# A change to a kernel

A Trainium2 kernel in raw Bass. Each change is traced through the code before it is run; then its result is given, and at the end why.

## The inputs

From the reference program:

~~~python
D_MODEL = 1024
BATCH = 1
SEQ = 1024
DEPTH = 2
N_HEADS_A = 8
HEAD_DIM = 64
WIDTH_A = N_HEADS_A * HEAD_DIM
N_IDX_HEADS = 8
IDX_DIM = 32
TOPK_MAX = 256
Q_BLOCK = 128
IDX_SCALE = (N_IDX_HEADS ** -0.5) * (IDX_DIM ** -0.5)
N_GROUPS_B = 8
GROUP_DIM_B = 64
WIDTH_B = N_GROUPS_B * GROUP_DIM_B
CHUNK = 128
IN_SPLITS = (WIDTH_A, HEAD_DIM, HEAD_DIM, N_IDX_HEADS * IDX_DIM, IDX_DIM, N_IDX_HEADS, WIDTH_B, WIDTH_B)
IN_WIDTH = WIDTH_A + 2 * HEAD_DIM + N_IDX_HEADS * IDX_DIM + IDX_DIM + N_IDX_HEADS + 2 * WIDTH_B
CONV_WIDTH = 31
D_FF = 4 * D_MODEL
ROPE_THETA = 10000.0
EPS = 1e-6
N_EVEN = (DEPTH + 1) // 2
N_ODD = DEPTH // 2
kernel_name = "hybrid_dsa_gmlp_conformer_block"
_drawn_inputs = setup_inputs
def setup_inputs(seed: int = 0) -> dict:
    key = jax.random.key(seed)
    ks = jax.random.split(key, 24)
    f32 = jnp.float32
    nrm = lambda k, shape, scale: jax.random.normal(k, shape, f32) * scale
    gain = lambda k, shape: 1.0 + 0.05 * jax.random.normal(k, shape, f32)
    x = jax.random.normal(ks[0], (BATCH, SEQ, D_MODEL), f32)
    offs = jax.random.randint(ks[1], (BATCH, 1), 0, 1024, dtype=jnp.int32)
    positions = (offs + jnp.arange(SEQ, dtype=jnp.int32)[None, :]).astype(jnp.int32)
    return {
        "x": x,
        "positions": positions,
        "ev_g_norm": gain(ks[2], (N_EVEN, D_MODEL)),
        "ev_w_in": nrm(ks[3], (N_EVEN, D_MODEL, IN_WIDTH), D_MODEL ** -0.5),
        "ev_g_q": gain(ks[4], (N_EVEN, HEAD_DIM)),
        "ev_g_k": gain(ks[5], (N_EVEN, HEAD_DIM)),
        "ev_g_kidx": gain(ks[6], (N_EVEN, IDX_DIM)),
        "ev_g_vb": gain(ks[7], (N_EVEN, WIDTH_B)),
        "ev_w_s": nrm(ks[8], (N_EVEN, N_GROUPS_B, CHUNK, CHUNK), 0.5 * CHUNK ** -0.5),
        "ev_b_s": 1.0 + nrm(ks[9], (N_EVEN, N_GROUPS_B, CHUNK), 0.05),
        "ev_w_out": nrm(ks[10], (N_EVEN, WIDTH_A + WIDTH_B, D_MODEL), (WIDTH_A + WIDTH_B) ** -0.5),
        "od_g_norm": gain(ks[11], (N_ODD, D_MODEL)),
        "od_w_pw1": nrm(ks[12], (N_ODD, D_MODEL, 2 * D_MODEL), D_MODEL ** -0.5),
        "od_w_dw": nrm(ks[13], (N_ODD, CONV_WIDTH, D_MODEL), CONV_WIDTH ** -0.5),
        "od_b_dw": nrm(ks[14], (N_ODD, D_MODEL), 0.01),
        "od_g_conv": gain(ks[15], (N_ODD, D_MODEL)),
        "od_w_pw2": nrm(ks[16], (N_ODD, D_MODEL, D_MODEL), D_MODEL ** -0.5),
        "ff_g_norm": gain(ks[17], (DEPTH, D_MODEL)),
        "ff_w1": nrm(ks[18], (DEPTH, D_MODEL, D_FF), D_MODEL ** -0.5),
        "ff_w2": nrm(ks[19], (DEPTH, D_FF, D_MODEL), 0.5 * D_FF ** -0.5),
    }
def setup_inputs(seed=0):
    import zlib
    import numpy as np
    out = dict(_drawn_inputs(seed))
    spreads = {}
    factors = {'ev_g_q': 8.0,
     'ev_g_k': 8.0,
     'ev_g_kidx': 5.064,
     'ev_g_vb': 7.143,
     'od_b_dw': 6.855,
     'ev_b_s': 4.107,
     'od_g_norm': 3.249,
     'od_g_conv': 3.043}
    for name, (base, spread) in spreads.items():
        noise = np.random.default_rng([zlib.crc32(name.encode()), seed]).standard_normal(out[name].shape)
        drawn = base * np.exp(spread * noise) if base else spread * noise
        out[name] = __import__('jax').numpy.asarray(drawn.astype(out[name].dtype))
    for name, factor in factors.items():
        out[name] = (out[name] * factor).astype(out[name].dtype)
    return out
~~~

## The kernel

This version passes the check below. Parts that the changes do not touch are left out, as marked.

~~~python
from contextlib import ExitStack
import numpy as np
import concourse.bass as bass
from concourse import mybir
ALU = mybir.AluOpType
ACT = mybir.ActivationFunctionType
F32 = mybir.dt.float32
F32R = mybir.dt.float32r
I32 = mybir.dt.int32
AX_X = mybir.AxisListType.X
P = 128
SEQ = 1024
D = 1024
KT = D // P
HALF = 512
HT = HALF // P
HEADS, HD = 8, 64
# ... lines 18 to 20 left out
GROUPS, GD = 8, 64
# ... lines 22 to 25 left out
KH = HD // 2 + ID // 2
C0 = 424
CHUNK_COLS = [C0, 512, 512, 512]
KV, QC, UC, VC = range(4)
NSTEP = 32
NEG = -1e30
TAKEN = -3e38
# ... lines 33 to 38 stand in the diff
          ("pw2", 0, PW2, 8), ("ff1", 0, FF1, 64), ("pw2", 1, PW2, 8), ("ff1", 1, FF1, 64)]
FIRST = {}
_n = 0
for _name, _half, _block, _count in STAGES:
    FIRST[_name, _half] = _n
# ... lines 44 to 53 stand in the diff
assert sum(TOPK_PLAN.values()) + len(TOPK_BESIDE) == LEFT_OUT
TOPK_ALONE = (30, 31)
# ... lines 56 to 69 stand in the diff
    found = [(k, 0, "k", t) for (at, k), t in KEYS_TURN.items() if at == s]
    found += [(k, 1, "qi", t) for (at, k), t in QI_TURN.items() if at == s]
    found += [(KT - 1 - (plan - 1 - n) * KT // plan, 2, "logit", first + n) for n in range(plan)]
    return sorted(found, key=lambda e: e[:2])
def planned_logits(s):
    return [n for _, _, kind, n in events(s) if kind == "logit"]
def transposition_groups():
    groups = []
    for s in range(NSTEP):
        for _, _, kind, t in events(s):
            if kind != "logit":
# ... lines 81 to 95 stand in the diff
CATS = [n for key, n in TR.items() if key[0] == "cat"]
LOGITS = [0, 0, 0]
for _t in range(2, 8):
    LOGITS.append(LOGITS[-1] + IH * ((_t + 4) // 4))
# ... lines 100 to 116 left out
def flat(buf, part, k):
    return buf[:, k, :] if part is None else buf[:, part, k, :]
def build(nc, x_t, positions, inv_freq, weights, gains, g_head, g_vb, w_s, b_s, w_dw, out_t):
    with ExitStack() as ctx:
        base = (nc.sbuf_base + 31) // 32 * 32
        def put(name, at, shape, dt=F32):
            size = int(np.prod(shape[1:])) * 4
            return nc.alloc_sbuf_tensor_at(name, shape, dt, offset=base + at), at + size
        KB = 1024
# ... lines 126 to 128 left out
        raw, _ = put("raw", 96 * KB, [P, 2, KT, P])
# ... lines 130 to 142 left out
        for half in range(2):
            odd_k, at_ki = put(f"odd_k_stack{half}", 126 * KB + half * 8 * KB, [P, 4, HD], F32R)
            odd_ki, _ = put(f"odd_ki_stack{half}", at_ki, [P, 3, ID], F32R)
            odd_stacks.append((odd_k, odd_ki))
        gh, a = put("gh", a, [P, HD + 2 * KH])
# ... lines 148 to 152 left out
        q_tok, _ = put("q_tok", 120 * KB, [P, 8, HEADS, HD])
        x_in, _ = put("x_in", 120 * KB, [P, KT, HALF])
        s_buf, a = put("s_buf", 0, [P, 2, SEQ])
        p_buf, a = put("p_buf", a, [P, 2, SEQ])
        pt_buf, a = put("pt_buf", a, [P, 2, SEQ])
        q_t0, a = put("q_t0", a, [P, HEADS, P], F32R)
        q_stack, a = put("q_stack", a, [P, HEADS, 2, HD], F32R)
        assert a <= 32 * KB
        k_t, a = put("k_t", 136 * KB, [P, SEQ], F32R)
        k_lo_t, a = put("k_lo_t", a, [P, SEQ], F32R)
        v_tok, a = put("v_tok", a, [P, 8, HD])
        score = [None, None]
        for t in range(2, 8):
            s, a = put(f"score{t}", a, [P, P * (t + 1)])
            score.append(s)
        early, _ = put("early", a, [P, 2, KT, P])
# ... lines 169 to 175 left out
        ones, a = put("ones", a, [P, P])
        tri, a = put("tri", a, [P, P])
        gain, a = put("gain", a, [P, 6, KT])
# ... lines 179 to 186 stand in the diff
        qi_t = [qi_t0, qi_t1]
        qi_stack, a = put("qi_stack", a, [P, IH, 3, ID], F32R)
        ki_t, a = put("ki_t", a, [P, SEQ], F32R)
# ... lines 190 to 195 left out
        mask2, _ = put("mask2", a, [P, 3 * P])
# ... lines 197 to 208 left out
        def yflat(k, at):
            return y_buf[:, k, bass.ds(at, HALF)]
        def gflat(g, k):
            return gain[:, g, bass.ds(k, 1)]
        psum = nc.alloc_psum_tensor("psum", [P, 8, HALF], F32)
        pos_f = small[:, 0:8]
        r_tok = small[:, 8:16]
# ... lines 216 to 222 stand in the diff
        r_k = pool_var[:, 4:8].rearrange("p (a b) -> p a b", a=2)
        r_v = pool_var[:, 8:10]
        w_idx = [small[:, 80 + 8 * n:88 + 8 * n] for n in range(4)]
        r_q = small[:, 112:176].rearrange("p (t h) -> p t h", t=8)
        x_slot = [[x_in[:, k] for k in range(KT)],
# ... lines 228 to 233 left out
        early_in = [sem("early_in0"), sem("early_in1")]
# ... lines 235 to 242 left out
        landed = [sem("landed0"), sem("landed1")]
        hi_up = sem("hi_up")
        first_lo = sem("first_lo")
        second_lo = sem("second_lo")
        lo_up = sem("lo_up")
# ... lines 248 to 250 left out
        prep_sum = sem("prep_sum")
# ... lines 252 to 260 left out
        tr_up = sem("tr_up")
# ... lines 262 to 269 left out
        qk_masked = sem("qk_masked")
        tri_made = sem("tri_made")
        exp_up = sem("exp_up")
        pv_up = sem("pv_up")
# ... lines 274 to 306 left out
                   ("pw1", 1): (hid_buf, None), ("pw2", 0): (h_buf, hid_buf), ("ff1", 0): (hid_buf, h_buf),
                   ("pw2", 1): (hid_buf, h_buf), ("ff1", 1): (h_buf, hid_buf)}
        def name_of(stage, half):
# ... lines 310 to 319 stand in the diff
            def unit(w, block_index, slot):
                sp.wait_ge(lo_up, w - 1)
                sp.dma_start(raw[:, slot], weights[block_index]).then_inc(landed[slot], 16)
            def x_tile(half, k):
                if half and k == 0:
                    sp.wait_ge(prep_lo, KT)
                    sp.wait_ge(prep_sq, KT)
                sp.dma_start(x_slot[half][k], x_t[k, :, half * HALF:(half + 1) * HALF]).then_inc(x_in_full[k], 16)
            sp.dma_start(raw[:, 0], weights[0]).then_inc(landed[0], 16)
            sp.dma_start(raw[:, 1], weights[1]).then_inc(landed[1], 16)
            x_tile(0, 0)
            for w in range(2, 4):
                sp.dma_start(early[:, w - 2], weights[w]).then_inc(early_in[w - 2], 16)
            for k in range(1, KT):
                x_tile(0, k)
            sp.dma_start(inv_f[:], inv_freq).then_inc(rope_in, 16)
# ... lines 336 to 350 stand in the diff
                for r in range(2):
                    unit(16 + 2 * i + r, 2 * i + r, r)
            with sp.Fori(2, 8) as i:
                for r in range(2):
                    unit(16 + 2 * i + r, 2 * i + r, r)
            def stream(first, first_block, start, count):
                with sp.Fori(start // 2, count // 2) as i:
                    for r in range(2):
                        unit(32 + first + 2 * i + r, first_block + 2 * i + r, r)
            for name, half, first_block, count in STAGES:
                first = FIRST[name, half]
                if (name, half) == ("wout", 0):
                    stream(first, first_block, 0, 4)
                    sp.wait_ge(z_read, NSTEP)
                    sp.wait_ge(spat_used, 8)
                    sp.wait_ge(q_done, 8)
                    sp.wait_ge(logit_used, LOGITS[8])
                    sp.wait_ge(tr_read, TR["q", 0, 0])
                    sp.dma_start(xt0[:], x_t[:, :, 0:HALF].rearrange("k p n -> p k n")).then_inc(x_full, 16)
                    stream(first, first_block, 4, count)
                    continue
                if (name, half) == ("wout", 1):
                    stream(first, first_block, 0, 4)
                    sp.wait_ge(q_split, 8)
                    sp.dma_start(xt1[:], x_t[:, :, HALF:SEQ].rearrange("k p n -> p k n")).then_inc(x_full, 16)
# ... lines 376 to 378 left out
                if (name, half) == ("pw2", 1):
                    sp.wait_ge(unit_read, FIRST["ff1", 0] + 64)
                    sp.dma_start(out_t[:, :, 0:HALF].rearrange("k p n -> p k n"), xt0[:]).then_inc(out_sem, 16)
            for k in range(KT):
                sp.wait_ge(unit_read, NUNIT - KT + 1 + k)
                sp.dma_start(out_t[k, :, HALF:SEQ], xt1[:, k]).then_inc(out_sem, 16)
            sp.wait_ge(out_sem, 16 * (1 + KT))
        @block.tensor
        def _(pe):
# ... lines 388 to 391 left out
            def sums_by_token(sums, bank=7):
                for j in range(HT):
                    mm = nc.tensor.matmul(psum[:, bank, j:j + 1], sums[:, j * P:(j + 1) * P], ones[:, 0:1],
                                          start=True, stop=True)
                mm.then_inc(stat_up, 1)
            def broadcast_rms():
                mm = nc.tensor.matmul(psum[:, 7, :], ones[:], diag, start=True, stop=True)
                mm.then_inc(stat_bc, 1)
            def transpose_group(key, parts):
# ... lines 401 to 409 left out
                tr.then_inc(tr_up, 1)
            pe.wait_ge(consts_up, CONSTS)
            def project(s):
# ... lines 413 to 415 left out
                before = user_of_bank_before(s)
                if before is not None:
                    pe.wait_ge(z_read, before + 1)
                if bank_of(s) == 2 and half:
                    pe.wait_ge(x_var, 2)
                if j == 0:
                    if s == 0:
                        pe.wait_ge(first_lo, 3)
                        pe.wait_ge(second_lo, 1)
                    else:
                        pe.wait_ge(lo_up, 4 * (s // 4 + 1))
                acc = psum[:, bank_of(s), 0:n]
                for k in range(KT):
                    if c == KV and j == 0:
                        pe.wait_ge(prep_lo, half * KT + k + 1)
                    mm = products(acc, h_buf[:, 0, k, j * P:(j + 1) * P], h_buf[:, 1, k, j * P:(j + 1) * P],
                                  wb[:, 0, k, 0:n], wb[:, 1, k, 0:n], k == 0, k == KT - 1)
                    if k == KT - 1:
                        mm.then_inc(z_up, 1)
# ... lines 435 to 448 left out
            def index_logits(n):
                t, h, c0, c1 = LOGIT_TILES[n]
                if n == LOGITS[t]:
                    pe.wait_ge(tr_read, max(TR["qi", t, 1], TR["k", t, 0]) + 1)
# ... lines 453 to 458 left out
            def spatial(t):
# ... lines 460 to 464 left out
                for g in range(GROUPS):
                    mm = nc.tensor.matmul(psum[:, 7, g * GD:(g + 1) * GD], ws[:, g, :], qz[:, g * GD:(g + 1) * GD],
                                          start=True, stop=True)
                mm.then_inc(spat_up, 1)
            def sums_of_x(half):
                pe.wait_ge(prep_sum, KT * (half + 1))
# ... lines 471 to 473 left out
            def indexer_and_sums(s, k):
                if s == 3 and k == 0 or s == 15 and k == KT - 1:
                    sums_of_x(s // 15)
                for at, _, kind, n in events(s):
                    if at == k:
                        {"k": turn_keys, "qi": turn_index_queries, "logit": index_logits}[kind](n)
            for s in range(NSTEP):
# ... lines 481 to 483 left out
            def attention(half):
                if half:
                    pe.wait_ge(unit_read, FIRST["wout", 1])
                def cat(t):
                    for g, src in ((0, b_tok[:, t, :]), (1, a_tok[:])):
                        if g:
                            pe.wait_ge(att_norm, t + 1)
                        transpose_group(("cat", t, g), lambda bank: [
                            (bank[:, i * P:(i + 1) * P], src[:, i * P:(i + 1) * P]) for i in range(4)])
                def queries(t):
                    pe.wait_ge(q_split, t + 1)
                    for g in range(2):
                        transpose_group(("q", t, g), lambda bank: [
                            (bank[:, i * P:(i + 1) * P],
                             q_stack[:, 4 * g + i].bitcast(F32).rearrange("p a d -> p (a d)")) for i in range(4)])
                def scores(a):
# ... lines 500 to 512 stand in the diff
                        if a == 0:
                            pe.wait_ge(tri_made, 1)
                        mm = nc.tensor.matmul(dst[:, t * P:(t + 1) * P], ident[:], tri_up[:], start=False, stop=True)
                    mm.then_inc(qk_up, 1)
                def turn_probs(a):
                    t = a // 8
# ... lines 519 to 525 stand in the diff
                    pe.wait_ge(tr_read, TR["p", a, (t + 4) // 4 - 1] + 1)
                    if h == 0 and t % 4:
                        pe.wait_ge(att_norm, t)
# ... lines 529 to 552 stand in the diff
                if not isinstance(m, int) or m >= 4:
                    pe.wait_ge(unit_read, m - 3)
                for k in range(KT):
                    if ready is not None:
                        pe.wait_ge(ready, ready_at + k + 1)
                    cols = slice(slot * P, (slot + 1) * P)
                    mm = products(psum[:, slot, :], w_buf[:, 0, k, cols], w_buf[:, 1, k, cols],
                                  operand[:, 0, k, :], operand[:, 1, k, :], k == 0, k == KT - 1)
                mm.then_inc(unit_up, 1)
            def units(first, count, operand, ready=None, ready_at=0, after=()):
                for r in range(4):
                    unit(first + r, r, operand, ready if r == 0 else None, ready_at)
                    for at, job in after:
                        if at == r:
                            job()
                if count > 4:
                    with pe.Fori(1, count // 4) as i:
                        for r in range(4):
                            unit(first + 4 * i + r, r, operand)
            def rms_jobs(name, prep):
                def take():
                    pe.wait_ge(prep_sum, KT * (PREP[prep] + 1))
# ... lines 575 to 618 left out
        def _(pool):
# ... lines 620 to 634 left out
            pool.sem_inc(lo_up, 4)
# ... lines 636 to 643 left out
            def split_z(w):
                wb, cols, src = z_block(w)
                split_lo(w, src, wb[:, 0, :, cols], wb[:, 1, :, cols], first_lo if w < 4 else lo_up)
            T = nc.gpsimd.tensor_tensor
            def rope(x, t, heads, d):
                h = d // 2
                at = slice(0, h) if d == HD else slice(HD // 2, KH)
# ... lines 651 to 659 left out
            def index_queries(s, t):
                pool.wait_ge(z_read, s + 1)
                pool.wait_ge(rope_up, 1)
                if t > 2:
                    pool.wait_ge(tr_up, TR["qi", t - 1, 1] + 1)
# ... lines 665 to 669 left out
            def queries(s, t):
                pool.wait_ge(z_read, s + 1)
                pool.wait_ge(z_sq, t + 1)
                link(T(q_tok[:, t], q_tok[:, t], gh[:, None, 0:HD].broadcast_to([P, HEADS, HD]), ALU.mult))
                pool.wait_ge(z_proc, s + 1)
                link(nc.gpsimd.tensor_scalar(r_q[:, t, :], r_q[:, t, :], 1.0 / HD, EPS, ALU.mult, ALU.add))
                link(T(r_q[:, t, :], r_q[:, t, :], minus_half[:], ALU.pow))
                link(T(q_tok[:, t], q_tok[:, t], r_q[:, t, :][:, :, None].broadcast_to([P, HEADS, HD]), ALU.mult))
                rope(q_tok[:, t], t, HEADS, HD)
# ... lines 679 to 682 left out
            def rms_keys(s, t, n):
# ... lines 684 to 686 left out
                nc.gpsimd.tensor_scalar(pool_var[:, 0:1], st_k[:, t % 2, 0:1], 1.0 / HD, EPS, ALU.mult, ALU.add)
                link(nc.gpsimd.tensor_scalar(pool_var[:, 1:2], st_k[:, t % 2, 1:2], 1.0 / ID, EPS, ALU.mult, ALU.add))
                T(r_k[:, t % 2, :], pool_var[:, 0:2], minus_half[:, 0:2], ALU.pow).then_inc(r_up, 1)
            def rms_v(s, t, n):
                pool.wait_ge(z_read, s + 1)
                pool.wait_ge(r_up, n)
# ... lines 693 to 699 stand in the diff
                                    pattern=[[0, GROUPS], [1, P]], channel_multiplier=-1).then_inc(ws_up, 1)
            for s in range(NSTEP):
                c, t = s // 4 % 4, s // 16 * 4 + s % 4
# ... lines 703 to 708 stand in the diff
                if c == KV:
                    rms_keys(s, t, nth_rms)
                elif c == VC:
                    rms_v(s, t, nth_rms)
                for w in behind[1:]:
                    split_z(w)
                if s in QI_ROTATE:
                    t = QI_ROTATE[s]
# ... lines 717 to 720 left out
            def split_main(m, slot):
                cols = slice(slot * P, (slot + 1) * P)
                split_lo(32 + m, raw[:, slot % 2], w_buf[:, 0, :, cols], w_buf[:, 1, :, cols])
            for m in range(AHEAD):
                split_main(m, m)
            for t in range(len(Q_ROTATE), 8):
                queries(t // 4 * 16 + 4 + t % 4, t)
            def units(first, count, job=None, last=False):
                def group(i):
                    for r in range(4):
                        if not (last and isinstance(i, int) and i == count // 4 - 1 and r >= 4 - AHEAD):
                            split_main(first + 4 * i + r + AHEAD, (r + AHEAD) % 4)
                        if job:
                            job(i, r)
                with pool.Fori(0, count // 4 - last) as i:
# ... lines 736 to 760 left out
            for name, half, _, count in STAGES:
# ... lines 762 to 764 left out
                elif name == "pw1":
                    if half == 0:
                        pool.wait_ge(cat_lo, 16)
                        pool.wait_ge(pv_up, 64)
# ... lines 769 to 795 left out
        def _(act):
# ... lines 797 to 803 left out
            def prep(k, src, dst, g):
                nc.scalar.activation(flat(dst, 0, k), src, ACT.Copy, scale=gflat(g, k)).then_inc(prep_hi, 1)
            def square(n0, k, ring, src):
                n = n0 + k
                if not isinstance(n, int) or n >= 2:
                    wait_apart(act, prep_sum, n - 1, passed_s)
                nc.scalar.activation(sq_ring[:, ring], src, ACT.Square).then_inc(prep_sq, 1)
            def split_z(w):
# ... lines 812 to 821 stand in the diff
            link(nc.scalar.activation(junk[:, 0:KT], gain[:, 0, :], ACT.Square))
            for w in range(4):
                split_z(w)
# ... lines 825 to 832 stand in the diff
                half, c, j = s // 16, s // 4 % 4, s % 4
                t = 4 * half + j
                src, r = psum[:, bank_of(s), 0:CHUNK_COLS[c]], r_tok[:, t:t + 1]
# ... lines 836 to 838 left out
                if c == KV:
# ... lines 840 to 846 left out
                    for n, (at, d) in enumerate(((0, HD // 2), (HD // 2, ID // 2))):
                        nc.scalar.activation(junk[:, n * HD:n * HD + 2 * d].rearrange("p (a d) -> p a d", a=2),
                                             keys[:, :, at:at + d], ACT.Square, scale=r,
                                             accum_out=st_k[:, t % 2, n:n + 1])
                    nc.scalar.activation(v_tok[:, t, :], src[:, V0:V0 + HD], ACT.Copy, scale=r)
                    nc.scalar.activation(zt[:, t % 3], src, ACT.Copy, scale=r).then_inc(z_read, 1)
                elif c == QC:
# ... lines 854 to 856 left out
                    nc.scalar.activation(qz[:], src, ACT.Square, scale=r).then_inc(z_sq, 1)
                    nc.scalar.activation(q_tok[:, t].rearrange("p h d -> p (h d)"), src, ACT.Copy, scale=r
                                         ).then_inc(z_read, 1)
                elif c == UC:
                    nc.scalar.activation(b_tok[:, t, :], src, ACT.Gelu_apprx_tanh, scale=r).then_inc(z_read, 1)
                else:
# ... lines 863 to 865 left out
                    link(nc.scalar.activation(qz[:], src, ACT.Gelu_apprx_tanh, scale=r))
                    nc.scalar.activation(src, qz[:], ACT.Square, accum_out=vsum[:, t % 2:t % 2 + 1]
                                         ).then_inc(z_read, 1)
            def keys_out(t):
                act.wait_ge(tr_up, TR["k", t, 0] + 1)
                bank, cols = psum[:, 4 + TR["k", t, 0] % 3, :], slice(t * P, (t + 1) * P)
                nc.scalar.copy(k_t[:, cols], bank[:, 0:P])
                nc.scalar.copy(k_lo_t[:, cols], bank[:, P:2 * P])
                nc.scalar.copy(ki_t[0:3 * ID, cols], bank[0:3 * ID, 2 * P:3 * P]).then_inc(tr_read, 1)
            def index_queries_out(t):
# ... lines 876 to 881 stand in the diff
                                   psum[0:3 * ID, 4 + n % 3, :]).then_inc(tr_read, 1)
            def relu(n):
                t, h, c0, c1 = LOGIT_TILES[n]
# ... lines 885 to 889 left out
                nc.scalar.activation(tmp[:, n % 2, 0:c1 - c0], psum[:, 2 + n % 2, 0:c1 - c0], ACT.Relu
                                     ).then_inc(logit_relu, 1)
            for s in range(NSTEP):
                for w in units_behind(s):
                    split_z(w)
                if s == 15:
                    act.wait_ge(z_up, 16)
                    for k in range(KT):
                        act.wait_ge(x_in_full[k], 32)
                        prep(k, x_slot[1][k], h_buf, G_EV)
# ... lines 900 to 902 left out
                if s in X_SQUARES:
                    for k in X_SQUARES[s]:
                        act.wait_ge(x_in_full[k], 32)
                        square(KT, k, k % 2, x_slot[1][k])
            def split_main(m, slot, landings):
                if not isinstance(m, int) or m >= 4:
                    act.wait_ge(unit_up, m - 3)
                if isinstance(m, int) and m < 4:
                    act.wait_ge(z_up, NSTEP)
                act.wait_ge(landed[slot % 2], 16 * landings)
                nc.scalar.activation(w_buf[:, 0, :, slot * P:(slot + 1) * P], raw[:, slot % 2], ACT.Copy
                                     ).then_inc(hi_up, 1)
            def attention(half):
                def bank_out(key, dst, rows=slice(0, P), cols=HALF):
                    n = TR[key]
                    act.wait_ge(tr_up, n + 1)
                    return nc.scalar.copy(dst, psum[rows, 4 + n % 3, 0:cols])
                def cat(t):
                    j = t % 4
                    for g in range(2):
                        n = TR["cat", t, g]
                        act.wait_ge(tr_up, n + 1)
                        nc.scalar.copy(hid_buf[:, 0, branch_rows(g), j * P:(j + 1) * P],
                                       psum[:, 4 + n % 3, :].rearrange("p (k n) -> p k n", k=4)).then_inc(cat_hi, 1)
                        act.wait_ge(cat_hi, 2 * t + g + 1)
                        act.sem_inc(tr_read, 1)
                if half == 0:
                    act.wait_ge(z_up, NSTEP)
                def queries(t):
                    for g in range(2):
                        bank_out(("q", t, g), q_t[t % 2][:, 4 * g:4 * g + 4, :].rearrange("p h n -> p (h n)")
# ... lines 934 to 946 stand in the diff
                        n = P * (t + 1)
# ... lines 948 to 967 stand in the diff
                def group(i):
# ... lines 969 to 975 stand in the diff
                    for i in range(count // 4):
                        group(i)
                    return
                with act.Fori(0, count // 4 - last) as i:
# ... lines 980 to 982 left out
            def final(first, half, name, g, dst):
                n0 = KT * PREP[name]
                def job(i, r):
                    k = 4 * i + r
                    wait_apart(act, unit_read, first + 4 * i + r + 1, passed_s)
                    prep(k, flat(xt[half], None, k), dst, g)
                    square(n0, k, r % 2, flat(xt[half], None, k))
                return job
            def again(half, name, g, dst):
                n0 = KT * PREP[name]
                def job(i, r):
                    k = 4 * i + r
                    prep(k, flat(xt[half], None, k), dst, g)
                    square(n0, k, r % 2, flat(xt[half], None, k))
                return job
            def swish(half, dst):
                def job(i, r):
# ... lines 1000 to 1005 left out
                    nc.scalar.activation(flat(dst, 0, k), v_ring[:, r % 2], ACT.Copy).then_inc(act_hi, 1)
# ... lines 1007 to 1080 left out
        def _(dve):
# ... lines 1082 to 1117 left out
            def add_squares(n, ring):
                dve.wait_ge(prep_sq, n + 1)
                if not isinstance(n, int) or n >= 1:
                    dve.wait_ge(prep_sum, n)
                V.tensor_tensor(sq_sum[:], sq_sum[:], sq_ring[:, ring], ALU.add).then_inc(prep_sum, 1)
# ... lines 1123 to 1125 left out
            def rms_x(half):
# ... lines 1127 to 1129 left out
                V.tensor_scalar(st_v, psum[:, 2 if half else 7, 0:HT], 1.0 / D, EPS, ALU.mult, ALU.add).then_inc(x_var, 1)
            dve.sem_inc(conv_sum, CREDIT)
            clear_sum()
            wb, cols, src = z_block(1)
            dve.wait_ge(hi_up, 2)
            V.tensor_tensor(wb[:, 1, :, cols], src, wb[:, 0, :, cols].bitcast(F32), ALU.subtract).then_inc(second_lo, 1)
# ... lines 1136 to 1167 left out
            def process_keys(s, t, n):
# ... lines 1169 to 1184 left out
                if t >= 2:
                    dve.wait_ge(tr_up, TR["k", t - 2, 0] + 1)
# ... lines 1187 to 1209 left out
            def gate_v(t):
                dve.wait_ge(spat_up, t + 1)
                groups = psum[:, 7, :].rearrange("p (g d) -> p g d", g=GROUPS)
                link(V.tensor_tensor(groups, groups, bs[:][:, :, None].broadcast_to([P, GROUPS, GD]), ALU.add))
                V.tensor_tensor(b_tok[:, t, :], b_tok[:, t, :], psum[:, 7, :], ALU.mult).then_inc(spat_used, 1)
            def index_scores(n):
                t, h, c0, c1 = LOGIT_TILES[n]
                dve.wait_ge(logit_relu, n + 1)
                scores = score[t][:, ::-1] if t == 2 else score[t][:]
                dst, src, w = scores[:, c0:c1], tmp[:, n % 2, 0:c1 - c0], w_idx[t % 4][:, h:h + 1]
# ... lines 1220 to 1229 left out
            def topk_maxima(z, tiles, done):
                if not isinstance(done, int) or done:
                    wait_apart(dve, topk_step, done - (len(tiles) - 1) + z, passed_v)
                V.max(top8[z], score[tiles[z]][:]).then_inc(topk_step, 1)
# ... lines 1234 to 1248 left out
            def split_queries(t):
                dve.wait_ge(q_done, t + 1)
                if t % 4:
                    dve.wait_ge(tr_up, TR["q", t - 1, 1] + 1)
# ... lines 1253 to 1258 left out
            for s in range(NSTEP):
# ... lines 1260 to 1280 left out
                else:
                    if t % 4:
                        gate_v(t - 1)
                    if s == 31:
                        dve.wait_ge(z_up, NSTEP)
# ... lines 1286 to 1296 left out
            def attention(half):
                def cat(t):
                    j = t % 4
                    for g in range(2):
                        n = TR["cat", t, g]
                        dve.wait_ge(cat_hi, 2 * t + g + 1)
                        cols = slice(j * P, (j + 1) * P)
                        V.tensor_tensor(hid_buf[:, 1, branch_rows(g), cols],
                                        psum[:, 4 + n % 3, :].rearrange("p (k n) -> p k n", k=4),
                                        hid_buf[:, 0, branch_rows(g), cols].bitcast(F32), ALU.subtract
                                        ).then_inc(cat_lo, 1)
                def normalise(t):
                    dve.wait_ge(exp_up, 8 * t + 8)
                    link(V.reciprocal(r_inv, row_sum[t % 2]))
                    dve.wait_ge(pv_up, 8 * t + 8)
                    V.tensor_tensor(a_tok[:].rearrange("p (n d) -> p n d", n=HEADS),
                                    psum[:, 7, :].rearrange("p (n d) -> p n d", n=HEADS),
                                    r_inv[:, :, None].broadcast_to([P, HEADS, HD]), ALU.mult).then_inc(att_norm, 1)
                def mask(t):
                    if t >= 2:
                        dve.wait_ge(topk_step, {2: 4 * LEFT_OUT, 3: STEPS_01, 4: STEPS_01 + 4 * ROUNDS
                                                }.get(t, STEPS_01 + 8 * ROUNDS))
                        if t == 2:
                            link(V.tensor_scalar(mask2[:], score[t][:, ::-1], 0.1 * NEG, -NEG, ALU.is_lt, ALU.mult))
                        else:
                            link(V.tensor_scalar(score[t][:], score[t][:], 0.9 * TAKEN, -NEG, ALU.is_gt, ALU.mult))
                first, end = 32 * half, 32 * half + 32
                if half == 0:
                    V.tensor_scalar(tri_up[:], tri[:], -1.0, None, ALU.mult).then_inc(tri_made, 1)
                mask(4 * half)
                for a in range(first, end):
# ... lines 1328 to 1348 stand in the diff
                    if a == 0:
                        gate_v(7)
                    for n in range(sum(TOPK_HEADS[:a]), sum(TOPK_HEADS[:a + 1])):
# ... lines 1352 to 1358 left out
            def units(first, count, *jobs):
# ... lines 1360 to 1364 left out
                with dve.Fori(0, count // 4) as i:
                    group(i)
            def add_residual(first, half):
                def job(i, r):
# ... lines 1369 to 1373 left out
                    V.tensor_tensor(x, x, psum[:, r, :], ALU.add).then_inc(unit_read, 1)
                return job
            def final(half, name, g, dst):
                n0 = KT * PREP[name]
                def job(i, r):
                    prep(n0, 4 * i + r, r % 2, flat(xt[half], None, 4 * i + r), dst, g)
                return job
            def convolve(half, first_step, end_step):
                for n in range(first_step, end_step):
                    k, ct = CONV_ORDER[n]
                    acc = psum[:, CONV_BANK + ct % 3, :]
# ... lines 1385 to 1500 left out
def kernel(**inputs):
# ... lines 1502 to 1505 left out
    def units_of(w):
        rows, cols = w.shape
# ... lines 1508 to 1518 left out
    weights = np.concatenate(z_blocks + [units_of(np.asarray(inputs["ev_w_out"])[0])[0], mlp_blocks(0),
# ... lines 1520 to 1548 left out
~~~

## The check

Each version is built for the chip and then run in the instruction-level simulator with its race detector on. The run must end, and the outputs must be finite and agree with the reference within bounds. A version can fail by a data race, a semaphore race, a deadlock, NaN or inf, wrong values, a read of memory that it has not written, or a refusal by the build. The simulator fills memory that was never written with NaN and refuses most reads of bytes that still belong to an earlier tile.

## Change 1, to the kernel above

~~~diff
--- before.py
+++ after.py
@@ -33,6 +33,7 @@
 G_EV, G_FF0, G_OD, G_CONV, G_FF1, B_DW = range(6)
 ZB = 16
 WOUT, FF0, PW1, PW2, FF1 = ZB, ZB + 8, ZB + 72, ZB + 88, ZB + 96
+EARLY = (2, 3, 6, 7)
 NBLOCK = ZB + 160
 STAGES = [("wout", 0, WOUT, 8), ("ff0", 0, FF0, 64), ("wout", 1, WOUT, 8), ("pw1", 0, PW1, 16),
           ("ff0", 1, FF0, 64), ("pw1", 1, PW1, 16),
@@ -44,10 +45,12 @@
     _n += _count
 NUNIT = _n
 AHEAD = 3
-CAT_AT, Q_AT = 4, 6
+NORM_AT, CAT_AT, Q_AT = (3, 2), (5, 4), 6
+IN_FLIGHT = (4, 2)
+TURN_LAG = (3, 2)
 KEYS_TURN = {(5, 3): 0, (6, 1): 1, (6, 7): 2, (7, 6): 3, (19, 1): 4, (20, 1): 5, (21, 1): 6, (22, 1): 7}
 QI_TURN = {(5, 5): 2, (7, 0): 3, (20, 4): 4, (22, 2): 5, (24, 0): 6, (26, 0): 7}
-LOGIT_PLAN = {7: 8, 8: 8, 21: 4, 22: 6, 23: 6, 24: 8, 25: 8, 26: 8, 27: 8, 28: 4, 29: 4, 30: 4, 31: 4}
+LOGIT_PLAN = {7: 8, 8: 6, 9: 2, 21: 4, 22: 6, 23: 6, 24: 8, 25: 8, 26: 8, 27: 8, 28: 4, 29: 4, 30: 4, 31: 4}
 TOPK_PLAN = {9: 2, 10: 2, 11: 2}
 TOPK_BESIDE = (12, 13, 14, 15, 20, 21, 22, 23, 28, 29)
 LEFT_OUT = P // 8
@@ -56,14 +59,14 @@
 TOPK_BEHIND = [4 * LEFT_OUT + 2 * n for n in range(len(TOPK_ALONE), ROUNDS - LEFT_OUT)]
 TOPK_HEADS = [n < len(TOPK_BEHIND) for n in range(64)]
 STEPS_01 = 2 * (LEFT_OUT + ROUNDS)
-X_SQUARES = {8: (0, 1, 2), 9: (3, 4, 5), 10: (6, 7)}
+X_SQUARES = {4: (0, 1), 5: (2, 3, 4), 6: (5, 6, 7)}
 SPATIAL_AT = {13: 0, 14: 1, 15: 2, 18: 3, 29: 4, 30: 5, 31: 6}
-QI_ROTATE = {3: 2, 6: 3, 18: 4, 20: 5, 22: 6, 25: 7}
+QI_ROTATE = {3: 2, 5: 3, 18: 4, 20: 5, 22: 6, 25: 7}
 Q_ROTATE = {7: 0, 11: 1, 23: 2, 27: 3}
 LOGIT_TILES = [(t, h, c0, min(c0 + HALF, P * (t + 1))) for t in range(2, 8) for h in range(IH)
                for c0 in range(0, P * (t + 1), HALF)]
 def units_behind(s):
-    return {0: (s + 4, s + 5), 1: (s + 5,), 2: (s + 5,), 3: ()}[s % 4] if s < NSTEP - 4 else ()
+    return {0: (s + 4, s + 5), 1: (s + 5,), 2: (s + 5,), 3: ()}[s % 4] if 4 <= s < NSTEP - 4 else ()
 def events(s):
     plan = LOGIT_PLAN.get(s, 0)
     first = sum(n for at, n in LOGIT_PLAN.items() if at < s)
@@ -81,15 +84,16 @@
                 groups += [(kind, t, g) for g in range(1 + (kind == "qi"))]
     for half in range(2):
         groups += [("q", 4 * half, 0), ("q", 4 * half, 1)]
-        for a in range(32 * half, 32 * half + 34):
+        lag = TURN_LAG[half]
+        for a in range(32 * half, 32 * half + 32 + lag):
             t, h = a // 8, a % 8
             if a < 32 * half + 32:
-                if h == CAT_AT and t % 4:
+                if h == CAT_AT[half] and t % 4:
                     groups += [("cat", t - 1, 0), ("cat", t - 1, 1)]
                 if h == Q_AT and t % 4 < 3:
                     groups += [("q", t + 1, 0), ("q", t + 1, 1)]
-            if a >= 32 * half + 2:
-                groups += [("p", a - 2, g) for g in range(((a - 2) // 8 + 4) // 4)]
+            if a >= 32 * half + lag:
+                groups += [("p", a - lag, g) for g in range(((a - lag) // 8 + 4) // 4)]
         groups += [("cat", 4 * half + 3, 0), ("cat", 4 * half + 3, 1)]
     return {key: n for n, key in enumerate(groups)}
 TR = transposition_groups()
@@ -179,8 +183,8 @@
         wdw, a = put("wdw", a, [P, KT, CONV])
         small, a = put("small", a, [P, 176])
         at_sums = a
+        sq_ring, a = put("sq_ring", a, [P, 2, HALF])
         sq_sum, a = put("sq_sum", a, [P, HALF])
-        sq_ring, a = put("sq_ring", a, [P, 2, HALF])
         again = a
         qi_t0, a = put("qi_t0", again, [P, IH, P], F32R)
         qi_t1, _ = put("qi_t1", at_sums, [P, IH, P], F32R)
@@ -216,7 +220,7 @@
         st_v, st_y, st_a = small[:, 16:20], small[:, 20:24], small[:, 24:28]
         top8 = [small[:, 28:36], small[:, 36:44]]
         row_sum = [small[:, 44:52], small[:, 52:60]]
-        neg_max = small[:, 60:62]
+        neg_max = small[:, 60:64]
         r_inv = small[:, 64:72]
         vsum = small[:, 72:74]
         st_k = small[:, 74:78].rearrange("p (a b) -> p a b", a=2)
@@ -310,10 +314,21 @@
             return f"{stage}_{half}"
         def stacks_of(t):
             return odd_stacks[t // 4] if t % 2 else (k_stack, ki_stack)
+        def slot(buf, a, n):
+            if a < 32:
+                return buf[:].rearrange("p a (b n) -> p (a b) n", b=2)[:, a % 4, 0:n]
+            return buf[:, a % 2, 0:n]
+        def logits_of(a, n):
+            if a < 32:
+                return psum[:, a % 4, 0:n]
+            return psum[:, 2 * (a % 2):2 * (a % 2) + 2, :].rearrange("p b n -> p (b n)")[:, 0:n]
+        def bias_of(a):
+            at = a % IN_FLIGHT[a // 32]
+            return neg_max[:, at:at + 1]
         def z_block(w):
             at = w % 4 * P
             n = min(P, CHUNK_COLS[w // 4 % 4] - at)
-            src = early[:, w - 2, :, 0:n] if w in (2, 3) else raw[:, w % 2, :, 0:n]
+            src = (early if w in EARLY else raw)[:, w % 2, :, 0:n]
             return (hid_buf, w_buf)[w // 4 % 2], slice(at, at + n), src
         @block.sync
         def _(sp):
@@ -336,15 +351,17 @@
             sp.dma_start(pos_i[:], positions).then_inc(rope_in, 16)
             for dst, src in ((gh[:], g_head), (gvb[:], g_vb), (bs[:], b_s), (ws[:], w_s)):
                 sp.dma_start(dst, src).then_inc(consts_in, 16)
-            for w in range(4, 6):
-                sp.wait_ge((first_lo, second_lo)[w - 4], 1)
-                sp.dma_start(raw[:, w % 2], weights[w]).then_inc(landed[w % 2], 16)
+            for w, buf, arrived, lo, at in ((4, raw, landed, first_lo, 1), (5, raw, landed, second_lo, 1),
+                                            (6, early, early_in, first_lo, 2), (7, early, early_in, first_lo, 3)):
+                sp.wait_ge(lo, at)
+                sp.dma_start(buf[:, w % 2], weights[w]).then_inc(arrived[w % 2], 16)
             sp.dma_start(wdw[:], w_dw).then_inc(consts_in, 16)
-            for w in range(6, 8):
-                unit(w, w, w % 2)
             for k in range(KT):
                 x_tile(1, k)
-            with sp.Fori(4, 8) as i:
+            for w in range(8, 10):
+                sp.wait_ge(lo_up, w - 3)
+                sp.dma_start(raw[:, w % 2], weights[w]).then_inc(landed[w % 2], 16)
+            with sp.Fori(5, 8) as i:
                 for r in range(2):
                     unit(2 * i + r, 2 * i + r, r)
             with sp.Fori(0, 2) as i:
@@ -500,13 +517,14 @@
                     t, h = a // 8, a % 8
                     if h == 0:
                         pe.wait_ge(tr_read, TR["q", t, 1] + 1)
-                    if a >= 2:
-                        pe.wait_ge(qk_masked, a - 1)
-                    if 2 <= a < 18:
-                        pe.wait_ge(exp_up, a - 1)
+                    before = a - IN_FLIGHT[half]
+                    if before >= 0:
+                        pe.wait_ge(qk_masked, before + 1)
+                        if before < 16:
+                            pe.wait_ge(exp_up, before + 1)
                     for c0 in range(0, P * (t + 1), HALF):
                         c1 = max(min(c0 + HALF, P * (t + 1)), c0 + 2 * P)
-                        dst = psum[:, 2 * (a % 2) + c0 // HALF, 0:c1 - c0]
+                        dst = psum[:, (2 * (a % 2) if half else a % 4) + c0 // HALF, 0:c1 - c0]
                         nc.tensor.matmul(dst, q_t[t % 2][:, h, :], k_t[:, c0:c1], start=True, stop=False)
                         mm = nc.tensor.matmul(dst, q_t[t % 2][:, h, :], k_lo_t[:, c0:c1], start=False, stop=t >= 2)
                     if t < 2:
@@ -519,7 +537,7 @@
                     pe.wait_ge(exp_up, a + 1)
                     for g in range((t + 4) // 4):
                         transpose_group(("p", a, g), lambda bank: [
-                            (bank[:, (b % 4) * P:(b % 4 + 1) * P], p_buf[:, a % 2, b * P:(b + 1) * P])
+                            (bank[:, (b % 4) * P:(b % 4 + 1) * P], slot(p_buf, a, SEQ if half else HALF)[:, b * P:(b + 1) * P])
                             for b in range(4 * g, min(4 * g + 4, t + 1))])
                 def values(a):
                     t, h = a // 8, a % 8
@@ -529,24 +547,25 @@
                     if a == 0:
                         pe.wait_ge(spat_used, 8)
                     for b in range(t + 1):
-                        mm = nc.tensor.matmul(psum[:, 7, h * HD:(h + 1) * HD], pt_buf[:, a % 2, b * P:(b + 1) * P],
+                        mm = nc.tensor.matmul(psum[:, 7, h * HD:(h + 1) * HD], slot(pt_buf, a, SEQ if half else HALF)[:, b * P:(b + 1) * P],
                                               v_tok[:, b, :], start=(b == 0), stop=(b == t))
                     mm.then_inc(pv_up, 1)
                 first, end = 32 * half, 32 * half + 32
                 queries(4 * half)
                 if half == 0:
                     spatial(7)
-                for a in range(first, end + 3):
+                lag = TURN_LAG[half]
+                for a in range(first, end + lag + 1):
                     if a < end:
-                        if a % 8 == CAT_AT and a // 8 % 4:
+                        if a % 8 == CAT_AT[half] and a // 8 % 4:
                             cat(a // 8 - 1)
                         if a % 8 == Q_AT and a // 8 % 4 < 3:
                             queries(a // 8 + 1)
                         scores(a)
-                    if first + 2 <= a < end + 2:
-                        turn_probs(a - 2)
-                    if a >= first + 3:
-                        values(a - 3)
+                    if first + lag <= a < end + lag:
+                        turn_probs(a - lag)
+                    if a >= first + lag + 1:
+                        values(a - lag - 1)
                 cat(4 * half + 3)
             def unit(m, slot, operand, ready=None, ready_at=0):
                 pe.wait_ge(lo_up, 32 + m + 1)
@@ -693,7 +712,7 @@
                 link(nc.gpsimd.tensor_scalar(pool_var[:, 2:3], vsum[:, t % 2:t % 2 + 1], 1.0 / HALF, EPS,
                                              ALU.mult, ALU.add))
                 T(r_v[:, t % 2:t % 2 + 1], pool_var[:, 2:3], minus_half[:, 0:1], ALU.pow).then_inc(r_up, 1)
-            for w in (0, 2, 3):
+            for w in (0, 2, 3, 4, 5, 6):
                 split_z(w)
             pool.wait_ge(consts_in, CONSTS_IN)
             nc.gpsimd.affine_select(out=ws[:], in_=ws[:], compare_op=ALU.is_ge, fill=0.0, base=0,
@@ -703,6 +722,8 @@
                 nth_rms = s // 16 * 8 + s % 16 // 12 * 4 + s % 4
                 if s in (0, 15):
                     rms_x(s // 15)
+                if s == 0:
+                    split_z(7)
                 behind = units_behind(s)
                 for w in behind[:1]:
                     split_z(w)
@@ -812,10 +833,10 @@
                 wb, cols, src = z_block(w)
                 if w >= 8 and w % 4 == 0:
                     act.wait_ge(z_up, w - 4)
-                if w in (2, 3):
-                    act.wait_ge(early_in[w - 2], 16)
+                if w in EARLY:
+                    act.wait_ge(early_in[w % 2], 16 * (w // 4 + 1))
                 else:
-                    act.wait_ge(landed[w % 2], 16 * (w // 2 + (w < 2)))
+                    act.wait_ge(landed[w % 2], 16 * (w // 2 + 1 - (w >= 4) - (w >= 8)))
                 nc.scalar.activation(wb[:, 0, :, cols], src, ACT.Copy).then_inc(hi_up, 1)
             act.dma_start(gain[:], gains).then_inc(gains_in, 16)
             act.wait_ge(gains_in, 16)
@@ -825,8 +846,10 @@
             for k in range(KT):
                 act.wait_ge(x_in_full[k], 16)
                 prep(k, x_slot[0][k], h_buf, G_EV)
-            for k in range(KT):
-                square(0, k, k % 2, x_slot[0][k])
+            for w in range(4, 8):
+                split_z(w)
+                for k in (2 * w - 8, 2 * w - 7):
+                    square(0, k, k % 2, x_slot[0][k])
             act.wait_ge(rope_arg, 1)
             nc.scalar.activation(rope_tables[:], rope_tables[:], ACT.Sin).then_inc(rope_up, 1)
             def evacuate(s):
@@ -876,6 +899,8 @@
                 for g in range(2):
                     n = TR["qi", t, g]
                     act.wait_ge(tr_up, n + 1)
+                    if t == 3:
+                        act.wait_ge(prep_sum, 2 * KT)
                     if t > 3:
                         act.wait_ge(logit_up, LOGITS[t - 1])
                     nc.scalar.copy(qi_t[t % 2][0:3 * ID, 4 * g:4 * g + 4, :].rearrange("p h n -> p (h n)"),
@@ -934,13 +959,14 @@
                                  ).then_inc(tr_read, 1)
                 first, end = 32 * half, 32 * half + 32
                 queries(4 * half)
-                for a in range(first, end + 2):
+                lag, slots = TURN_LAG[half], IN_FLIGHT[half]
+                for a in range(first, end + lag):
                     t, h = a // 8, a % 8
                     if a in (2, 4, 6):
                         m = a // 2 - 1
-                        split_main(m, m, 16 + m // 2)
+                        split_main(m, m, 15 + m // 2)
                     if a < end:
-                        if h == CAT_AT and t % 4:
+                        if h == CAT_AT[half] and t % 4:
                             cat(t - 1)
                         if h == Q_AT and t % 4 < 3:
                             queries(t + 1)
@@ -948,20 +974,19 @@
                         if h == 0 and t % 4 >= 2:
                             act.wait_ge(att_norm, t - 1)
                         act.wait_ge(qk_masked, a + 1)
-                        if a >= first + 2:
-                            act.wait_ge(tr_up, TR["p", a - 2, ((a - 2) // 8 + 4) // 4 - 1] + 1)
-                        logits = s_buf[:, a % 2, 0:n] if t >= 2 else psum[:, 2 * (a % 2), 0:n]
-                        nc.scalar.activation(p_buf[:, a % 2, 0:n], logits, ACT.Exp,
-                                             bias=neg_max[:, a % 2:a % 2 + 1], scale=-1.0,
+                        if a >= first + slots:
+                            act.wait_ge(tr_up, TR["p", a - slots, ((a - slots) // 8 + 4) // 4 - 1] + 1)
+                        logits = slot(s_buf, a, n) if t >= 2 else logits_of(a, n)
+                        nc.scalar.activation(slot(p_buf, a, n), logits, ACT.Exp, bias=bias_of(a), scale=-1.0,
                                              accum_out=row_sum[t % 2][:, h:h + 1]).then_inc(exp_up, 1)
-                    if a >= first + 2:
-                        b = a - 2
+                    if a >= first + lag:
+                        b = a - lag
                         n = P * (b // 8 + 1)
-                        if b >= 2:
-                            act.wait_ge(pv_up, b - 1)
+                        if b >= slots:
+                            act.wait_ge(pv_up, b - slots + 1)
                         for g in range((b // 8 + 4) // 4):
                             cols = min(HALF, n - g * HALF)
-                            bank_out(("p", b, g), pt_buf[:, b % 2, g * HALF:g * HALF + cols], cols=cols
+                            bank_out(("p", b, g), slot(pt_buf, b, n)[:, g * HALF:g * HALF + cols], cols=cols
                                      ).then_inc(tr_read, 1)
                 cat(4 * half + 3)
             def units(first, count, job=None, last=False):
@@ -969,7 +994,7 @@
                     for r in range(4):
                         if not (last and isinstance(i, int) and i == count // 4 - 1 and r >= 4 - AHEAD):
                             split_main(first + 4 * i + r + AHEAD, (r + AHEAD) % 4,
-                                       16 + first // 2 + 2 * i + (r + AHEAD) // 2)
+                                       15 + first // 2 + 2 * i + (r + AHEAD) // 2)
                         if job:
                             job(i, r)
                 if first == 0:
@@ -1328,21 +1353,21 @@
                     t, h = a // 8, a % 8
                     n = P * (t + 1)
                     dve.wait_ge(qk_up, a + 1)
-                    logits = psum[:, 2 * (a % 2):2 * (a % 2) + 2, :].rearrange("p b n -> p (b n)")
-                    s, m = s_buf[:, a % 2], neg_max[:, a % 2:a % 2 + 1]
-                    if a >= 2:
-                        dve.wait_ge(exp_up, a - 1)
+                    if a >= IN_FLIGHT[half]:
+                        dve.wait_ge(exp_up, a - IN_FLIGHT[half] + 1)
+                    logits, m = logits_of(a, n), bias_of(a)
                     if t >= 2:
-                        V.tensor_tensor_reduce(out=s[:, 0:n], in0=logits[:, 0:n], in1=(mask2 if t == 2 else score[t])[:], scale=1.0,
+                        V.tensor_tensor_reduce(out=slot(s_buf, a, n), in0=logits,
+                                               in1=(mask2 if t == 2 else score[t])[:], scale=1.0,
                                                scalar=-NEG, op0=ALU.add, op1=ALU.min, accum_out=m
                                                ).then_inc(qk_masked, 1)
                     else:
-                        V.tensor_reduce(m, logits[:, 0:n], AX_X, ALU.min).then_inc(qk_masked, 1)
-                    if h == 2 and t % 4:
+                        V.tensor_reduce(m, logits, AX_X, ALU.min).then_inc(qk_masked, 1)
+                    if h == NORM_AT[half] and t % 4:
                         if t % 4 >= 2:
                             dve.wait_ge(cat_hi, 2 * (t - 1))
                         normalise(t - 1)
-                    if h == CAT_AT and t % 4:
+                    if h == CAT_AT[half] and t % 4:
                         cat(t - 1)
                     if h == Q_AT - 3 and t % 4 < 3:
                         split_queries(t + 1)
~~~

### Trace

1. The hunks, in order.
- Constants: `EARLY = (2, 3, 6, 7)`, `NORM_AT`, `CAT_AT`, `IN_FLIGHT = (4, 2)`, `TURN_LAG = (3, 2)`. `LOGIT_PLAN` moves two logits from step 8 to 9.
- `X_SQUARES` moves to steps 4 to 6, `QI_ROTATE` t=3 to step 5, and `units_behind` is empty below s=4.
- `transposition_groups` uses the lag and cat position of each half.
- `sq_ring` and `sq_sum` swap places; `neg_max` becomes four columns.
- New helpers `slot`, `logits_of`, `bias_of`; `z_block` source by `EARLY`.
- SP: blocks 6, 7 go to `early`, x tiles of half 1 precede blocks 8, 9, and the loop starts at 5.
- PE: score banks a%4 in half 0, later turns and values.
- Pool: blocks 4 to 7 split up front. ACT: landing counts, splits between squares, `prep_sum` wait, four-slot softmax. DVE: the same slots.

2. Landings on `raw` slot 0: w=0, 4, 8, 10, ..., 30. `w // 2 + 1 - (w >= 4) - (w >= 8)` gives 1, 2, 3, 4, and 14 for w=30. Main m=0 is then landing 15, matching `15 + m // 2`. In `units`, m=first+4i+r+3 gives m//2 = first//2+2i+(r+3)//2, so the count agrees. `early_in[w % 2]` wants 16 for w=2 and 32 for w=6; two DMAs supply these.

3. Are source buffers overwritten too soon? Pool splits 0, 2, 3 increment `first_lo` in that order. Block 4 waits for 1 (w=0 done), block 6 for 2 (w=2 done), block 7 for 3 (w=3 done), and block 5 for `second_lo`. With the credit of 4, split w leaves `lo_up` at w+1. Block 8 waits 5 (w=4 done), block 9 waits 6, and block 10 waits 9 (w=8 done). Each slot is free.

4. Does startup close a cycle? ACT split 4 needs landing 2, which needs only Pool split 0. ACT split 7 needs `first_lo` 3. Pool splits 4 to 6 need ACT highs that precede squares 4 and 5 or earlier. Pool `rms_x(0)` needs all squares, and the last of these follow ACT split 7, which does not need Pool's low split 7. For their weight blocks PE steps 0 to 3 wait on `first_lo` and `second_lo` only. Step 4 wants `lo_up` 8, supplied by `split_z(7)` at s=0. The next split, w=8, is at s=4 behind `z_up` 4. No cycle.

5. `early` is put without advancing `a`, so later buffers share its bytes, and its use now lasts until `lo_up` 8. Those names, and the list `x_slot[1]`, are left out. A buffer first written from step 8 is ordered by PE's `lo_up` 8 wait. A buffer written sooner would collide, but no printed line shows one.

6. `qi_t1` has 8*128*4 = 4096 bytes at `at_sums`. `sq_ring` now has exactly those bytes; `sq_sum` lies past them. ACT squares half 1 at steps 4 to 6, and `qi_t1` is first written at step 7 behind `act.wait_ge(prep_sum, 2 * KT)`, so all 16 additions have read the ring. `sq_sum` survives until `sums_of_x(1)` at step 15. Its second clear is in the left-out DVE loop. If it follows `X_SQUARES` it is right; a fixed step would not be. That stays open.

7. Logits: 8+6+2 = 16 in half 0, and the plan totals 80, equal to 8+8+4*16. `TOPK_PLAN` starts at step 9, where logits 14 and 15 now fall. Whether DVE runs `index_scores` ahead of the maxima there is left out. Pool's rotation of t=3 at step 5 waits for the transposition of qi 2 at event (5, 5); PE reaches it with `lo_up` 8 already given.

8. Banks in half 0: n is at most 512, so each score needs one bank. Scores 1 and 3 newly take banks 1 and 3. Who last touched them? Projections and logits, read by ACT, and in bank 1 ACT's own write of the squares at step 31. Before score 0 PE waits for `tr_read` of ("q", 0, 1), an ACT increment issued after every evacuation and relu; the Trainium skill's PSUM page calls ScalarE's queue strict FIFO, and the increment fires on completion of that copy. This closes the reads and that write.
Score 4 reuses bank 0 after `qk_masked` 1 and `exp_up` 1. Score 20 (before=16) needs `qk_masked` only, since exp reads `s_buf` from t=2. Score 32 takes banks 0, 1 with `qk_masked` 31, covering 28 and 29; score 33 takes 2, 3 with 32.

9. SBUF slots: `slot` views [P,2,1024] as [P,4,512], index a%4. DVE waits `exp_up` a-3 before rewriting slot and bias; exp a waits for p(a-4) transposed; pt slot b waits `pv_up` b-3, so value b-4 is done. At the seam DVE a=32 waits `exp_up` 31 and slot 0 holds 28 and 29; b=32 waits `pv_up` 31. `neg_max` ends at 64 where `r_inv` starts.

10. Order of transposition groups: PE at a does cat, queries, then probs a-3; ACT does cat, queries, exp a, then p a-3; the table lists the same. Last half 0 trip: turn 31 at a=34, value 31 at a=35. Range end+lag+1 = 36 covers it.

11. Does the middle trip lock? DVE at a=11 signals `qk_masked` 12, then `normalise(0)` wants `pv_up` 8. PE at 11 does score 11 (needs `qk_masked` 8), turn 8 (`exp_up` 9), value 7, whose pt copy ACT made at a=10. Value 8 at PE 12 wants `att_norm` 1, which is then met. Cat at 13: PE transposes need p7 and p8 read, done by ACT at 10 and 11. DVE's cat follows `qk_up` 14, and PE reaches score 13 after its cat. Queries at 14 reuse a cat bank, whose DVE read at 13 can finish. `normalise(1)` at 19 wants `cat_hi` 2, given at 13. ACT a=16 wants `att_norm` 1. No cycle. Half 1 keeps lag 2, two slots and its old places.

12. Operands: the new exp and reduce inputs are single-bank PSUM or SBUF, and the masked add has one PSUM input. Nothing there is illegal.

13. Weighing: all printed counts, slots and waits agree. The open places are the `sq_sum` clear, the sharing of `early`, and the order of logits and maxima at step 9. The riskiest new access is the score write to banks 1 and 3, closed by `pe.wait_ge(tr_read, TR["q", t, 1] + 1)`. The forecast is a pass; were it to fail, wrong values from the clear or the step 9 order would come first.

Verdict before the run: it passes the check (chance of passing: 76 in 100).

### Result

The version passed the check. It also gave the right result on a Trainium2 chip.

## Why change 1 passed

A near version read memory that it had not written, or went out of bounds:

~~~text
RuntimeError: Attempt to read data for sbuf tensor sq_sum_101 (id: 58) accessed memory that's potentially conflicting with
  - qi_t1_104 (line 128, 
~~~

From that version to this one:

~~~diff
--- before.py
+++ after.py
@@ -184,6 +184,6 @@
         small, a = put("small", a, [P, 176])
         at_sums = a
+        sq_ring, a = put("sq_ring", a, [P, 2, HALF])
         sq_sum, a = put("sq_sum", a, [P, HALF])
-        sq_ring, a = put("sq_ring", a, [P, 2, HALF])
         again = a
         qi_t0, a = put("qi_t0", again, [P, IH, P], F32R)
@@ -900,4 +900,6 @@
                     n = TR["qi", t, g]
                     act.wait_ge(tr_up, n + 1)
+                    if t == 3:
+                        act.wait_ge(prep_sum, 2 * KT)
                     if t > 3:
                         act.wait_ge(logit_up, LOGITS[t - 1])
~~~

The most fragile place is `qi_t1`, put at `at_sums` over the square sums. It takes 8·128·4 = 4096 bytes. The change moves `X_SQUARES` to steps 4 to 6, before `QI_TURN` fills `qi_t1` for t=3 at step 7, while `sums_of_x(1)` reads `sq_sum` only at step 15.

With `sq_ring` placed first, its 2·512·4 = 4096 bytes are exactly what `qi_t1` covers, and `sq_sum` lies past them. The ring is dead once every addition has read it, which `act.wait_ge(prep_sum, 2 * KT)` (16) ensures before the copy. The next fill of `qi_t1`, t=5 from step 22, comes after step 15.

The near version had `sq_sum` first, so `qi_t1` covered all its 2048 bytes and the first ring slot, and it lacked the wait. Its message names a read of `sq_sum` conflicting with `qi_t1`. It does not name the reader. The wait alone, or the order alone, was not run.

Before the change the order was harmless in plan: the squares began at step 8, after the copy for t=3; the lines holding them behind its readers are left out. The deciding rule, that shared bytes must be dead before reuse, comes from the code's placements and the message.

The trace in hindsight. The forecast was right. Step 6 decided it: it counted 4096 bytes for both `qi_t1` and `sq_ring`, put `sq_sum` past them, and closed the copy with the wait for 16 additions. No step that carried the verdict is false. Step 5 is too strict in one sentence: PE's wait for `lo_up` 8 stands at step 4 (`4 * (s // 4 + 1)`), so a buffer written behind the products of steps 4 to 7 is ordered too, and would not collide merely for being written before step 8.

Steps 5, 6 and 7 left three points on unprinted lines: the other users of the bytes of `early`, the second clear of `sq_sum`, and the order of logits 14 and 15 against the maxima at step 9. The simulator pass and the right result on the chip show no fault from any of them in those runs; the lines themselves remain unseen.

To carry over. When a producer moves earlier in a kernel with hand-placed overlapping buffers, recount which bytes each alias covers and check that every value still needed lies outside them, and that the rest is dead behind a wait before the alias is written.
